# A change to a kernel

A Trainium2 kernel in raw Bass. Each change is traced through the code before it is run; then its result is given, and at the end why.

## The inputs

From the reference program:

~~~python
D_MODEL = 1024
BATCH = 1
SEQ = 1024
DEPTH = 1
DEC_BATCH = 8
DEC_SEQ = 1
PAST_LEN = 256
PAGE_SIZE = 128
N_HEADS = 8
HEAD_DIM = 64
V_DIM = 2 * HEAD_DIM
QK_WIDTH = N_HEADS * 2 * HEAD_DIM
ATTN_WIDTH = N_HEADS * V_DIM
ROPE_THETA = 10000.0
Q_BLOCK = 128
POOL_WINDOWS = (2, 4, 8, 16)
POOL_GROUPS = len(POOL_WINDOWS)
POOL_GROUP_DIM = 128
POOL_WIDTH = POOL_GROUPS * POOL_GROUP_DIM
POOL_OUT_DIM = D_MODEL // POOL_GROUPS
POOL_BUF = max(POOL_WINDOWS) - 1
N_BRANCHES = 2
IN_COLS = 2 * QK_WIDTH + ATTN_WIDTH + POOL_WIDTH + N_BRANCHES * D_MODEL
N_GROUPS = 4
EXPERTS_PER_GROUP = 4
N_EXPERTS = N_GROUPS * EXPERTS_PER_GROUP
TOP_K_IN_GROUP = 2
EXPERT_FF = D_MODEL // 4
LN_EPS = 1e-5
SUBLN_EPS = 1e-5
N_MOD = 6
kernel_name = "hybrid_pool_diffattn_hmoe_decode_step"
~~~

The reference program's inputs, by name, type and shape:

~~~text
x_prompt: float32 [1, 1024, 1024]
x_sample: float32 [8, 1, 1024]
cache_k: float32 [1, 20, 128, 8, 2, 64]
cache_v: float32 [1, 20, 128, 8, 128]
state_pool: float32 [1, 8, 15, 512]
page_table: int32 [8, 2]
c_prompt: float32 [1, 1024]
c_sample: float32 [8, 1024]
w_ada: float32 [1, 1024, 6144]
b_ada: float32 [1, 6144]
w_in: float32 [1, 1024, 5632]
lambda_q1: float32 [1, 64]
lambda_k1: float32 [1, 64]
lambda_q2: float32 [1, 64]
lambda_k2: float32 [1, 64]
subln_g: float32 [1, 128]
w_pool: float32 [1, 4, 128, 256]
pool_scale: float32 [1, 1024]
w_out: float32 [1, 1024, 1024]
ln1_g: float32 [1, 1024]
ln1_b: float32 [1, 1024]
w_group: float32 [1, 1024, 4]
b_group: float32 [1, 4]
w_router: float32 [1, 1024, 16]
b_router: float32 [1, 16]
w_e_gate: float32 [1, 16, 1024, 256]
w_e_up: float32 [1, 16, 1024, 256]
w_e_down: float32 [1, 16, 256, 1024]
ln2_g: float32 [1, 1024]
ln2_b: float32 [1, 1024]
~~~

## The kernel

This version passes the check below. Parts that the changes do not touch are left out, as marked.

~~~python
from contextlib import ExitStack
import numpy as np
import concourse.bass as bass
from concourse import mybir
F32 = mybir.dt.float32
F32R = mybir.dt.float32r
BF16 = mybir.dt.bfloat16
I32 = mybir.dt.int32
U32 = mybir.dt.uint32
ALU = mybir.AluOpType
ACT = mybir.ActivationFunctionType
AX = mybir.AxisListType
P = 128
D = 1024
KC = D // P
SEQ = 1024
NS = 8
T = SEQ + NS
PIECE = T // 3
NT = SEQ // P
# ... lines 21 to 81 left out
    def __init__(self, sem, per, first=0):
        self.sem, self.per, self.first = sem, per, first
    def wait(self, eng, h, k):
        eng.wait_ge(self.sem, h * self.per + (self.first + k + 1))
    def wait_first(self, eng, k):
        eng.wait_ge(self.sem, k + 1)
class Again:
    def __init__(self, sem, last):
        self.sem, self.last = sem, last
    def wait(self, eng, value):
        eng.wait_ge(self.sem, self.last + value)
class Chain:
    def __init__(self, eng, sem):
        self.eng, self.sem, self.base, self.n = eng, sem, 0, 0
# ... lines 96 to 118 left out
def _build(nc, ctx, I, O):
    def sb(name, shape, dt):
        return ctx.enter_context(nc.sbuf_tensor(name, shape, dt))
    def sem(name):
        return ctx.enter_context(nc.semaphore(name))
# ... lines 124 to 148 left out
    ident, ones = const("ident"), const("ones")
# ... lines 150 to 152 left out
    OB = ctx.enter_context(nc.psum_tensor("OB", [P, 512], F32))
# ... lines 154 to 159 left out
    lamt = smp.take(4)
    sublng = smp.take(1)
    pscale = smp.take(8)
    modT = smp.take(144, 16, 9)
# ... lines 164 to 207 left out
    xr = f.take(9 * D, 9, D)
    crow = f.take(D)
    AW = 256
    modrow = [crow[:, D - AW * (b + 1):D - AW * b] for b in range(3)]
    ada_from = f.at - 3 * AW
    badab = [f.take(AW) for _ in range(3)]
    sTc = f.take(72, 8, 9)
    adaw = [f.take(KC * AW, KC, AW) for _ in range(2)]
# ... lines 216 to 221 left out
    hs32 = f.take(64, 8, 8)
    NADA = NMOD * D // AW
    EARLY = 8
    CHUNK = [0, 4, 1, 5, 2, 6, 3, 7] + list(range(EARLY, NADA))
    ABUF = [n % 3 for n in range(EARLY)] + [(n - EARLY) % 3 for n in range(EARLY, NADA)]
    LANES = 4
    LW = AW // LANES
# ... lines 229 to 233 left out
    hT = [r.take(KC * T, KC, T) for _ in range(2)]
    whl = [[r.take(KC * P, KC, P) for _ in range(2)] for _ in range(2)]
# ... lines 236 to 241 left out
    ada_row = sem("ada_row")
    ada_st = [sem(f"ada_st{i}") for i in range(3)]
    cT_done, silu_done, cT_copied = sem("cT_done"), sem("silu_done"), sem("cT_copied")
    modT_done, modT_copied = sem("modT_done"), sem("modT_copied")
    xT_done, h_hi, h_lo, hs_ready = sem("xT_done"), sem("h_hi"), sem("h_lo"), sem("hs_ready")
    h_full = sem("h_full")
    late_copied = sem("late_copied")
    lam_exp = sem("lam_exp")
    lam_sum = sem("lam_sum")
# ... lines 251 to 270 left out
    w_landed = [sem(f"w_landed{i}") for i in range(2)]
    w_hi = Event(sem("w_hi"), 5, 4)
    w_lo = Event(sem("w_lo"), 5, 4)
# ... lines 274 to 299 left out
    q32, k32, v32 = f.take(T), f.take(T), f.take(T)
    assert f.at - 3 * T >= ada_one + KC * AW // 2 - KC * P
    swp = [f.take(PIECE) for _ in range(2)]
    wraw2 = [f.take(KC * P, KC, P) for _ in range(2)]
    wraw = wraw2
    assert f_pool <= f.at - 2 * KC * P and f.at - KC * P <= NF - 1344
# ... lines 306 to 313 left out
    qhl = [r2.take(SEQ) for _ in range(2)]
    khl = [r2.take(SEQ) for _ in range(2)]
    vhl = [r2.take(SEQ, 8, P) for _ in range(2)]
# ... lines 317 to 338 left out
    mt32 = [at(a).rearrange("p (k n) -> p k n", k=KC) for a in (0, 1024, 2064)]
# ... lines 340 to 344 left out
    h2T = at(10968).rearrange("p (k n) -> p k n", k=KC)
# ... lines 346 to 349 left out
    wrgv = f.take(KC * 20, KC, 20)
    brg = f.take(20)
    rlv = f.take(180, 9, 20)
    wrg_wide = [F[:, 21240 + 20 * k:21240 + 20 * k + 32] for k in range(KC)]
    lane_sum, lane_sel = [at(7344 + P * i, P) for i in range(2)], at(7600, 20)
    lane_bank = [OB[:, 256 + P * i:256 + P * i + P] for i in range(2)]
    lanes_ready, lanes_copied = Again(pnT_ready.sem, H), Again(w8_done.sem, H)
    assert f.at <= NF - 18 * SLOT_TILES - P
    r3 = Pool_(R, NR)
    wo = [r3.take(KC * D, KC, D) for _ in range(2)]
    r3.at = 2 * KC * T
    mhl = [[r3.take(D, KC, P) for _ in range(2)] for _ in range(3)]
    WB = [AB[:, :], S[:, 0:1024], S[:, 1024:2048]]
    off3 = resum[:, 0:1]
    TABLES = 13
    def at3(n):
        t = NT if n == 0 else n - 1
        return t, NS if n == 0 else P
    wo_landed = [Again(ld_ada[i], 32 * ABUF.count(i)) for i in range(3)] + [Again(swap_landed[i], 64 * 3 * H) for i in range(2)]
    x3_landed, X3 = pool_st, 16 * 4
    off3_done, norm3_done = Again(comb.sem, 8 * H), Again(wt_hi.sem, 10 * H)
    mb_hi, mb_lo = Again(v_hi.sem, H), Again(bd_done.sem, H)
    wo_hi, wo_lo = sem("wo_hi"), sem("wo_lo")
    tab_landed = sem("tab_landed")
    m_landed = [Again(sem(f"m_landed{i}"), 0) for i in range(2)] + [Again(state_st, 16)]
# ... lines 375 to 410 left out
    r3.at = KC * 512 * 4 + 2 * D * 2
    row_hot = r3.take(18 * P, 18, P)
    r3.at = KC * 512 * 2
# ... lines 414 to 419 left out
    raw_g, raw_u = [[at(a, KC * FF).rearrange("p (k n) -> p k n", k=KC) for a in pair] for pair in ((12000, 0), (14048, 2048))]
# ... lines 421 to 427 left out
    gu = [[r4.take(KC * 512, KC, 512) for _ in range(2)] for _ in range(2)]
    dn = [[r4.take(2 * D, 2, D) for _ in range(2)] for _ in range(2)]
    hg = [[r4.take(D, KC, P) for _ in range(2)] for _ in range(2)]
# ... lines 431 to 443 left out
    f = Pool_(F, NF)
    f.at = 11264
    total5 = [f.take(1) for _ in range(3)]
    nmean5 = [f.take(1) for _ in range(3)]
    square5 = [f.take(1) for _ in range(3)]
    rstd5 = [f.take(1) for _ in range(3)]
    aident = f.take(P)
    assert f.at <= 12000
    f.at = f_tables
    g2b, l2g, l2b = [f.take(D) for _ in range(3)]
    x5_landed = [Again(ld_c, 48), Again(ld_x, 16 * 9), Again(ld_small, 16 * 8)]
    y5_landed = [Again(s_, 16 * (SLOT_TILES // 2)) for s_ in xg_landed] + [Again(sem(f"y5_landed{i}"), 0) for i in range(2, NT + 1)]
    out_st = Again(stT_ready, 1)
    tab5 = sem("tab5")
    mul5, sum5 = Again(h_full, 16), Again(ld_pool, 16)
    square_done, std5, mean_done, total_done = Again(h_hi, 17), Again(h_lo, 16), Again(xT_done, 17), Again(modT_copied, EARLY)
    out_ready, unit5 = Again(ada_done, NADA), Again(uT_copied, 8)
    COLS = (QC, KCOL, VC, GPC, GAC)
    U_CHUNKS = 4
    N_CHUNKS = 5 * H
    def chunk_of(s):
        if s < 3:
            return 0, s
        h, j = divmod(s - 3, 5)
        if h == H - 1:
            return h, 3 + j
        return (h + 1, j) if j < 3 else (h, j)
    def kind(g):
        h, c = chunk_of(g // 3)
        return h, 3 * c + g % 3
    def step_pieces(h, i):
# ... lines 475 to 478 left out
    PBANK = (PB, TB[1])
    UBANK = (TB[1], TB[1], TB[1], Sb[0])
    POOLBANK = (TB[0], OB)
    def late_after(n):
        return [EARLY + 2 + n + (n > 5) + (n > 8) + e for e in range(2 if n in (5, 8) else 1)]
    SQBANK = (Sb[1], Sb[3], TB[0])
    SQLAST = (Sb[2], OB, TB[0])
    LAST = 9 + 15 * (H - 1)
    def chunk_split(eng, s):
        eng.wait_ge(w_hi.sem, U_CHUNKS + s + 1)
        eng.wait_ge(w_lo.sem, U_CHUNKS + s + 1)
# ... lines 490 to 502 left out
    def _(sp):
        with nc.allow_non_contiguous_dma(reason="small tables by feature"):
# ... lines 505 to 507 left out
            def mod_store(n):
                sp.dma_start(mod_d[:, CHUNK[n] * AW:(CHUNK[n] + 1) * AW], modrow[ABUF[n]][0:9, 0:AW]).then_inc(ada_st[ABUF[n]], 16)
            def ada(n):
                b, col = ABUF[n], CHUNK[n] * AW
                if ada_turn(n) > 1:
                    sp.wait_ge(ada_row, max(m for m in range(n) if ABUF[m] == b) + 1)
                if n >= EARLY + 3:
                    mod_store(n - 3)
                sp.dma_start(adaw[b], w_ada[:, :, col:col + AW]).then_inc(ld_ada[b], 16)
                sp.dma_start(badab[b][0:9, 0:AW], I["b_ada"][:, col:col + AW].to_broadcast([9, AW])).then_inc(ld_ada[b], 16)
            ada(0)
            ada(1)
            for t in range(NT):
                sp.dma_start(xr[:, t, :], x_p[t * P:(t + 1) * P, :]).then_inc(ld_x, 16)
                if t == 3:
                    ada(2)
            sp.dma_start(xr[0:NS, NT, :], x_s).then_inc(ld_x, 16)
            for n in range(3, EARLY):
                ada(n)
            sp.dma_start(cossin, I["rope"]).then_inc(ld_small, 16)
            sp.dma_start(sublng, I["subln_g"][0].rearrange("(p o) -> p o", o=1)).then_inc(ld_small, 16)
            sp.dma_start(pscale, I["pool_scale"][0].rearrange("(k p) -> p k", p=P)).then_inc(ld_small, 16)
# ... lines 530 to 540 stand in the diff
                h, c = chunk_of(s)
                chunk_split(sp, s - 2)
# ... lines 543 to 549 stand in the diff
                w_lo.wait_first(sp, g - 2)
                wchunk(UC + g * P, g % 2)
                ada(EARLY + g + 1)
            for n in range(EARLY + 5, NADA):
                ada(n)
                if n == EARLY + 7:
                    sp.dma_start(O[7][0, :, 0:BUF - 1, :], I["state_pool"][0, :, 1:BUF, :]).then_inc(state_st, 16)
                if n == EARLY + 10:
                    chunk(0)
                if n == EARLY + 14:
                    chunk(1)
            for n in range(NADA - 3, NADA):
                sp.wait_ge(ada_row, n + 1)
# ... lines 563 to 567 left out
            def swap(g):
                h, n = kind(g)
                turn = 6 * h + n
                cols = slice((n % 3) * PIECE, (n % 3 + 1) * PIECE)
                dst, src_rows = swp[turn % 2], (q32, k32)[n // 3][:, cols]
# ... lines 573 to 699 left out
            for b in range(3):
                sp.wait_ge(ada_st[b], 16 * ABUF[EARLY:].count(b))
# ... lines 702 to 760 left out
            for t in range(NT + 1):
                out_ready.wait(sp, t + 1)
                sp.dma_start(y_p[t * P:(t + 1) * P, :] if t < NT else y_s, ya[t][0:P if t < NT else NS, :]).then_inc(out_st.sem, 16)
                if t == 2:
                    sp.dma_start(x5[NT][0:NS, :], x1_d[SEQ:T, :]).then_inc(x5_landed[2].sem, 16)
                    sp.dma_start(g2s[0:NS, :], mod_d[1:9, 5 * D:6 * D]).then_inc(tab5, 16)
            out_st.wait(sp, 16 * (NT + 1))
    @block.tensor
    def _(pe):
        mm, tr = nc.tensor.matmul, nc.tensor.transpose
        def mm3(out, w, m, start=True, stop=True):
            mm(out, w[0], m[1], start=start, stop=False)
            mm(out, w[1], m[0], start=False, stop=False)
            return mm(out, w[0], m[0], start=False, stop=stop)
        pe.wait_ge(ld_c, 48)
        pe.wait_ge(silu_done, 1)
        for k in range(KC):
            last = tr(TB[0][:, 9 * k:9 * k + 9], crow[0:9, k * P:(k + 1) * P], ident[0:9, 0:9])
        last.then_inc(cT_done, 1)
        pe.wait_ge(cT_copied, 1)
# ... lines 781 to 787 stand in the diff
            if n:
                pe.wait_ge(modT_copied, n)
            for q in range(2):
                last = tr(OB[:, 9 * q:9 * q + 9], modrow[n % 3][0:9, q * P:(q + 1) * P], ident[0:9, 0:9])
            last.then_inc(modT_done, 1)
        def x_columns(q):
            for m in range(4 * q, 4 * q + 4):
                if m == 0:
                    pe.wait_ge(ld_x, 16 * 9)
                if m >= 2:
                    pe.wait_ge(h_full, m - 1)
                for t in range(4):
                    last = tr(TB[m % 2][:, t * P:(t + 1) * P], xr[:, 4 * (m % 2) + t, (m // 2) * P:(m // 2 + 1) * P], ident)
                last.then_inc(xT_done, 1)
        for n in range(EARLY):
            if n >= 4:
                pe.wait_ge(ada_row, n - 3)
            ada(n, Sb[n % 4])
            if n >= 1:
# ... lines 807 to 812 stand in the diff
            pe.wait_ge(ld_ada[ABUF[n]], 32 * ada_turn(n))
            if n >= EARLY + 2:
                pe.wait_ge(late_copied, n - EARLY - 1)
            bank = Sb[2 + n % 2]
            for k in range(KC):
                for j in range(LANES):
                    last = mm(bank[32 * j:32 * j + 9, 0:LW], sTc[:, k, :], adaw[ABUF[n]][:, k, LW * j:LW * j + LW],
                              start=(k == 0), stop=(k == KC - 1), skip_group_check=True)
# ... lines 821 to 830 stand in the diff
            for k in range(KC):
                mm(bank[:, 0:PIECE], whl[b][0][:, k, :], x[1][:, k, :], start=(k == 0), stop=False)
                mm(bank[:, 0:PIECE], whl[b][0][:, k, :], x[0][:, k, :], start=False, stop=False)
            low()
            for k in range(KC):
                last = mm(bank[:, 0:PIECE], whl[b][1][:, k, :], x[0][:, k, :], start=False, stop=(k == KC - 1))
            return last
        def state_columns():
            pe.wait_ge(ld_pool, 16)
            for g in range(4):
                last = tr(TB[0][:, 120 * g:120 * g + 120], stt[0:120, g * P:(g + 1) * P], ident[0:120, 0:120])
            last.then_inc(stT_ready, 1)
        def turn_u(g):
# ... lines 844 to 846 left out
            tr(UBANK[g][0:BUF, 0:P], ubuf[g % 2][:, 16 + SEQ - BUF:16 + SEQ], ident)
            tr(UBANK[g][0:NS, P:2 * P], ubuf[g % 2][:, 16 + SEQ:16 + T], ident).then_inc(uT_ready, 1)
# ... lines 849 to 858 left out
        for g in range(4):
            w_hi.wait_first(pe, g)
            for s in range(3):
# ... lines 862 to 864 left out
                piece(g % 2, s, Sb[n % 2], lambda: w_lo.wait_first(pe, g)).then_inc(piece_ready.sem, 1)
# ... lines 866 to 874 left out
        def proj(g):
            if g % 3 == 0:
                pe.wait_ge(w_hi.sem, U_CHUNKS + g // 3 + 1)
            if g >= 2:
                copied(pe, g - 2)
            piece(g // 3 % 2, g % 3, PBANK[g % 2],
                  lambda: pe.wait_ge(w_lo.sem, U_CHUNKS + g // 3 + 1) if g % 3 == 0 else None).then_inc(piece_ready.sem, 1)
        def kv_rows(h, n):
# ... lines 883 to 887 left out
            bank = Sb[1 + 2 * (n % 2)]
            if n < 4:
                rows = (k32, v32)[n // 2]
                for t in range(4):
                    last = tr(bank[:, t * P:(t + 1) * P], rows[:, (4 * (n % 2) + t) * P:(4 * (n % 2) + t + 1) * P], ident)
            else:
                tr(bank[0:NS, 0:P], k32[:, SEQ:T], ident)
                last = tr(bank[0:NS, P:2 * P], v32[:, SEQ:T], ident)
            last.then_inc(kt_ready.sem, 1)
        def scores(h, i):
# ... lines 898 to 907 left out
            for a in range(0, L, 512):
                n = min(512, L - a)
                for x, y in ((0, 1), (1, 0), (0, 0)):
                    for m in range(2):
                        half = slice(HD * m, HD * m + HD)
                        mm(S[:, m * SEQ + a:m * SEQ + a + n], qhl[x][half, i * P:(i + 1) * P], khl[y][half, a:a + n],
                           start=(x == 0 and y == 1), stop=(x == 0 and y == 0), skip_group_check=True)
            for m in range(2):
                last = mm(S[:, m * SEQ + i * P:m * SEQ + L], identb[:, :], maskb[:, :], start=False, stop=True, skip_group_check=True)
            last.then_inc(s_ready.sem, 1)
        def turn(h, n):
# ... lines 919 to 934 left out
            for j in range(2):
                for t in range(2):
                    last = tr(TB[0][:, (2 * j + t) * P:(2 * j + t + 1) * P],
                              block_rows(h, 2 * p + t)[:, (2 * g + j) * P:(2 * g + j + 1) * P], ident)
            last.then_inc(t_ready.sem, 1)
        def product(h, n):
# ... lines 941 to 948 left out
            for j in range(2):
                last = mm3(OB[:, 0:256], [v[:, 2 * g + j, :] for v in vhl], [w[:, j, :] for w in wt[n % 2]],
                           start=(g == 0 and j == 0), stop=(g == p and j == 1))
            last.then_inc(pv_done.sem, 1)
        def queries(h):
            kt_copied.wait(pe, h, 4)
            bd_done.wait(pe, h, 0)
            for b in range(2):
                last = mm(Sb[1 + 2 * b], ones, Bd[:, 4 * b:4 * b + 4, :], start=True, stop=True)
            last.then_inc(qbc_ready.sem, 1)
        def squares(h):
# ... lines 960 to 967 left out
            for c in range(3):
                mm((SQBANK if h < H - 1 else SQLAST)[c][:, 0:PIECE], ones, sqr[:, c * PIECE:(c + 1) * PIECE], start=True, stop=True).then_inc(ms_ready.sem, 1)
        def page_rows(h):
            sT_done.wait(pe, h, 0)
            wt_lo.wait(pe, h, 2)
            for j in range(2):
                tr(TB[0][0:16, j * P:(j + 1) * P], sT[:, j, :], ident)
            mm(TB[0][0:16, PAST:PAST + 1], sE[:, :, :], ones[:, 0:1], start=True, stop=True).then_inc(sT_ready.sem, 1)
        def page_columns(h):
            pn_done.wait(pe, h, 0)
            wt_lo.wait(pe, h, 4)
            for j in range(2):
                tr(TB[0][:, j * 16:j * 16 + 16], ps32[0:16, j * P:(j + 1) * P], ident[0:16, 0:16])
            mm(TB[0][0:NS, 32:33], const("sel")[0:16, :], ps32[0:16, PAST:PAST + 1], start=True, stop=True).then_inc(pnT_ready.sem, 1)
        def page_values(h):
# ... lines 983 to 985 left out
            mm(TB[0][0:NS, 0:P], dgw[0:NS, :], vso, start=True, stop=False, skip_group_check=True)
# ... lines 987 to 991 left out
        def sample_columns(h):
            os_copied.wait(pe, h, 0)
            mm(TB[0][:, 0:NS], os32, const("lane"), start=True, stop=True).then_inc(osT_ready.sem, 1)
# ... lines 995 to 1115 left out
        def project(n, q, ks):
# ... lines 1117 to 1121 left out
            for k in ks:
                last = mm3(WB[b][:, 512 * q:512 * q + 512], [m[:, k, :] for m in mhl[b]],
                           [w[:, k, 512 * q:512 * q + 512] for w in wo], start=(k == 0), stop=(k == KC - 1))
            if q == 1 and ks[-1] == KC - 1:
                last.then_inc(wout_ready, 1)
        def turn_rows3(n, c, bank):
# ... lines 1128 to 1130 left out
            if bank is T0:
                pe.wait_ge(h2T_copied, 2 * n + c)
            for k in range(4 * c, 4 * c + 4):
                last = tr(bank[:, (k % 4) * P:(k % 4) * P + rows], h2t[n % 2][0:rows, k * P:(k + 1) * P], ident[0:rows, 0:rows])
            last.then_inc(h2T_ready, 1)
        def router(n):
# ... lines 1137 to 1140 left out
            for r in range(2):
                for j in range(4):
                    last = mm(lane_bank[n % 2][32 * j:32 * j + 32, 0:rows], wrg_wide[4 * r + j], h2T[:, 4 * r + j, 0:rows],
                              start=(r == 0), stop=(r == 1), skip_group_check=True)
            last.then_inc(lanes_ready.sem, 1)
        def logits(n):
            t, rows = at3(n)
            lanes_copied.wait(pe, n + 1)
            mm(OB[0:rows, 20 * t:20 * t + 20], lane_sum[n % 2][:, 0:rows], lane_sel, start=True, stop=True, skip_group_check=True).then_inc(rl_ready, 1)
# ... lines 1150 to 1174 left out
        mm(TB[1][:, 0:160], onesb[:, :], Mb[:, :], start=True, stop=True)
        mm(T0[:, 0:160], trib[:, :], Mb[:, :], start=True, stop=True).then_inc(pos_ready, 1)
        for c in range(2):
            pe.wait_ge(onehots, c + 1)
            for t in range(NT + 1):
                n, rows = 9 * c + t, P if t < NT else NS
                last = mm(OB[:, 0:SLOT_TILES], row_hot[0:rows, n, :], tile_tok[0:rows, n, :], start=(n == 0), stop=(n == 17))
        last.then_inc(idx_ready, 1)
        stage_end(pe, 1)
        def turn_rows(n, b, landed, later):
# ... lines 1185 to 1187 left out
            for k in range(KC):
                last = tr(TB[k // 4][:, (k % 4) * P:(k % 4 + 1) * P], xg[b][:, k * P:(k + 1) * P], ident)
# ... lines 1190 to 1192 left out
        def gate_up(n, b, later):
# ... lines 1194 to 1197 left out
            for q in range(2):
# ... lines 1199 to 1201 left out
                for k in range(4 * q, 4 * q + 4):
                    last = mm3(Sb[b], [x[:, k, :] for x in hg[b]], [w[:, k, :] for w in gu[b]], start=(k == 0), stop=(k == KC - 1))
            last.then_inc(gu_used, 1)
        def turn_act(n, later):
# ... lines 1206 to 1208 left out
            for c in range(2):
                last = tr(PB[:, c * P:(c + 1) * P], av[:, c * P:(c + 1) * P], ident)
# ... lines 1211 to 1223 left out
        def tile4(n, b, landed, before, more=True):
# ... lines 1225 to 1232 left out
        for c in range(2):
            for t in range(NT + 1):
                n, rows = 9 * c + t, P if t < NT else NS
                last = mm(PB[:, 0:SLOT_TILES], row_hot[0:rows, n, :].bitcast(F32), tile_w[0:rows, n, :], start=(n == 0), stop=(n == 17))
# ... lines 1237 to 1249 left out
        for t in range(NT + 1):
            rows = P if t < NT else NS
            bank = WB[t % 3]
            x5_landed[t // 4].wait(pe, 16 * 4 if t < NT else 16)
            if t >= 3:
                square_done.wait(pe, t - 2)
            for q in range(2):
                cols = slice(512 * q, 512 * q + 512)
                mm(bank[0:rows, cols], aident[0:rows, 0:rows], x5[t][0:rows, cols], start=True, stop=False)
            mul5.wait(pe, t + 1)
            for q in range(2):
                cols = slice(512 * q, 512 * q + 512)
                last = mm(bank[0:rows, cols], ident[0:rows, 0:rows], ya[t][0:rows, cols], start=False, stop=True)
            last.then_inc(sum5.sem, 1)
    @block.scalar
    def _(act):
        A = Chain(act, a_chain)
        def sig(ins, event, h, k):
            ins.then_inc(event.sem, 1)
            event.wait(act, h, k)
        def act_(out, in_, func=ACT.Copy, **kw):
            return nc.scalar.activation(out, in_, func, **kw)
        act.wait_ge(ld_c, 48)
        act_(crow[0:9, :], crow[0:9, :], ACT.Silu).then_inc(silu_done, 1)
# ... lines 1274 to 1292 stand in the diff
            if g:
                act.wait_ge(pool_ready, 6 * g)
            act_(wpr[0], wp32[:, g, :]).then_inc(pl_hi, 1)
            act.wait_ge(pooled_done, g + 1)
            act_(plr[0], pooled).then_inc(pl_hi, 1)
        def u_rows(g):
            act.wait_ge(uT_ready, g + 1)
            if g:
                act.wait_ge(u_st, 32 * g)
            act_(upo[0:BUF, :], UBANK[g][0:BUF, 0:P]).then_inc(uT_copied, 1)
            act_(uso[0:NS, :], UBANK[g][0:NS, P:2 * P]).then_inc(uT_copied, 1)
            act.wait_ge(uT_copied, 2 * g + 2)
            act.dma_start(O[4][0, 0, :, g * P:(g + 1) * P], upo[0:BUF, :]).then_inc(u_st, 16)
# ... lines 1306 to 1318 left out
        def late(n):
            act.wait_ge(ada_done, n + 1)
            if n >= EARLY + 3:
                act.wait_ge(ada_st[ABUF[n]], 16 * late_turn(n))
            for j in range(LANES):
                last = act_(modrow[ABUF[n]][0:9, LW * j:LW * j + LW], Sb[2 + n % 2][32 * j:32 * j + 9, 0:LW])
            last.then_inc(late_copied, 1)
        def split(s):
            act.wait_ge(w_landed[s % 2], raw_landed(s))
            if s >= 2:
                ready(act, 3 * (s - 2) + 2)
            act_(whl[s % 2][0], wraw2[s % 2]).then_inc(w_hi.sem, 1)
        def take(g):
            h, n = kind(g)
            cols = slice((n % 3) * PIECE, (n % 3 + 1) * PIECE)
# ... lines 1334 to 1343 left out
            bank = PBANK[g % 2][:, 0:PIECE]
            if n < 9:
                act_((q32, k32, v32)[n // 3][:, cols], bank).then_inc(piece_copied.sem, 1)
            elif n < 12:
# ... lines 1348 to 1355 left out
                act_(gate0[turn % 2] if h < H - 1 else q32[:, cols], bank, ACT.Tanh, scale=0.5).then_inc(piece_copied.sem, 1)
            else:
                act_((gate1 if h < H - 1 else k32)[:, cols], bank, ACT.Tanh, scale=0.5).then_inc(piece_copied.sem, 1)
            if g % 3 == 2 and g // 3 + 2 < N_CHUNKS and g != 8:
                split(g // 3 + 2)
        def rows(h, n):
# ... lines 1362 to 1368 left out
            if n == 0 and h == 0:
                for b in range(3):
                    act.wait_ge(ada_st[b], 16 * ABUF[EARLY:].count(b))
            bank = Sb[1 + 2 * (n % 2)]
            if n < 4:
                act_((kout, vt32)[n // 2][:, 4 * (n % 2):4 * (n % 2) + 4, :], bank.rearrange("p (a b) -> p a b", a=4)).then_inc(kt_copied.sem, 1)
            else:
                act_(kso, bank[0:NS, 0:P])
                act_(vso, bank[0:NS, P:2 * P]).then_inc(kt_copied.sem, 1)
        def operands_qk(h):
# ... lines 1379 to 1381 left out
            act_(qhl[0], q32[:, 0:SEQ], ACT.Copy, scale=SCALE)
            act_(khl[0], k32[:, 0:SEQ]).then_inc(qk_hi.sem, 1)
# ... lines 1384 to 1388 left out
        def exps(h, i):
# ... lines 1390 to 1393 left out
            act_(Pr[:, 0, 0:L], S[:, 0:L], ACT.Exp, bias=nmax[:, 0:1], accum_out=esum[:, 0:1])
            act_(Pr[:, 1, 0:L], S[:, SEQ:SEQ + L], ACT.Exp, bias=nmax[:, 1:2], accum_out=esum[:, 1:2]).then_inc(exp_done.sem, 1)
# ... lines 1396 to 1400 left out
        def outputs(h, p):
# ... lines 1402 to 1404 left out
            act_(O32[:, 256 * p:256 * p + 256], OB[:, 0:256]).then_inc(o_copied.sem, 1)
# ... lines 1406 to 1411 left out
        def inverse_rms(h):
# ... lines 1413 to 1416 left out
            act_(sqr, sqr, ACT.Exp, scale=-0.5).then_inc(rst_done.sem, 1)
        def page_exps(h):
            smx_done.wait(act, h, 0)
            act_(ps32[0:16, 0:PAST + 1], TB[0][0:16, 0:PAST + 1], ACT.Exp, scale=SCALE, bias=snm[0:16, :], accum_out=sss[0:16, :]).then_inc(sexp_done.sem, 1)
# ... lines 1421 to 1425 left out
        def sample_columns(h):
            osT_ready.wait(act, h, 0)
            act_(O32[:, SEQ:T], TB[0][:, 0:NS]).then_inc(osT_copied.sem, 1)
# ... lines 1429 to 1443 left out
        late(EARLY)
        late(EARLY + 1)
        w_split(1)
        for g in range(4):
            if 1 <= g < 3:
                w_split(g + 1)
# ... lines 1450 to 1588 left out
        def columns(n, c, bank):
# ... lines 1590 to 1593 left out
            act_(h2T[:, 4 * c:4 * c + 4, 0:rows], bank[:, :].rearrange("p (a b) -> p a b", a=4)[:, :, 0:rows]).then_inc(h2T_copied, 1)
# ... lines 1595 to 1668 left out
        act_(rt36[0], rt36[1], ACT.Exp).then_inc(route_exp_done, 1)
        act.wait_ge(route_exp, 2)
        act_(r9[2], r9[3], ACT.Exp).then_inc(route_exp_done, 1)
        act.wait_ge(route_exp_done, 2)
        act.wait_ge(h2T_copied, 18)
        def gate_up_hi(n, b, landed):
            act.wait_ge(e_landed[b], landed)
            for q in range(2):
                k = slice(4 * q, 4 * q + 4)
# ... lines 1678 to 1706 left out
        def tile4(n, b, i, before, more=True):
# ... lines 1708 to 1719 left out
        act.wait_ge(wout_ready, NT + 1)
# ... lines 1721 to 1735 left out
        def total(t):
            rows = P if t < NT else NS
            sum5.wait(act, t + 1)
            act_(x5[t][0:rows, :], WB[t % 3][0:rows, :], ACT.Identity, accum_out=total5[t % 3][0:rows, :]).then_inc(total_done.sem, 1)
        def squared(t):
            rows = P if t < NT else NS
            mean_done.wait(act, t + 1)
            act_(WB[t % 3][0:rows, :], x5[t][0:rows, :], ACT.Square, bias=nmean5[t % 3][0:rows, :], accum_out=square5[t % 3][0:rows, :]).then_inc(square_done.sem, 1)
            square_done.wait(act, t + 1)
            act_(rstd5[t % 3][0:rows, :], square5[t % 3][0:rows, :], ACT.Sqrt, scale=1.0 / D, bias=const("eps")[0:rows, :]).then_inc(std5.sem, 1)
        for t in range(NT + 1):
# ... lines 1747 to 1749 left out
        squared(NT)
    @block.vector
    def _(dve):
        V = Chain(dve, v_chain)
        TT, TS, STT = nc.vector.tensor_tensor, nc.vector.tensor_scalar, nc.vector.scalar_tensor_tensor
# ... lines 1755 to 1757 left out
        def mark(ins, semaphore, value):
            ins.then_inc(semaphore, 1)
            dve.wait_ge(semaphore, value)
        def rsum(out, in_):
            return nc.vector.tensor_reduce(out, in_, AX.X, ALU.add)
        def rmax(out, in_):
            return nc.vector.tensor_reduce(out, in_, AX.X, ALU.max)
        dve.wait_ge(ld_c, 48)
        V(nc.vector.tensor_copy(maskb[:, :], const("mask")))
        V(nc.vector.tensor_copy(identb[:, :], ident))
        V(nc.vector.tensor_copy(trib[:, :], const("tri")))
        V(nc.vector.tensor_copy(onesb[:, :], ones))
        dve.wait_ge(cT_done, 1)
        nc.vector.tensor_copy(sTc, TB[0][:, 0:72].rearrange("p (a b) -> p a b", a=8)).then_inc(cT_copied, 1)
        def h_part(m):
            dve.wait_ge(xT_done, m + 1)
            if m >= 2:
                dve.wait_ge(h_lo, m - 1)
# ... lines 1776 to 1782 stand in the diff
            mark(TS(modT[:, 2 * c:2 * c + 2, :], OB[:, 0:18].rearrange("p (a b) -> p a b", a=2), 1.0 if c >= 4 else 0.0, None, ALU.add),
                 modT_copied, n + 1)
        for n in range(EARLY):
            ada_sum(n, Sb[n % 4])
            if n >= 1:
                mod_columns(n - 1)
# ... lines 1789 to 1806 stand in the diff
        V(TT(coef, const("coef_b"), neglam, ALU.mult))
# ... lines 1808 to 1813 stand in the diff
        V(nc.vector.memset(sA[:, 0:16], 0.0))
        V(nc.vector.memset(sB[:, 0:16], 0.0))
        dve.wait_ge(stT_ready, 1)
        mark(nc.vector.tensor_copy(stall, TB[0][:, 0:480].rearrange("p (g n) -> p g n", g=4)), stT_copied, 1)
        def pooled_rows(g, win):
            ub = ubuf[g % 2]
            piece_copied.wait_first(dve, 3 * g + 2)
            cur = ub
            for l in range(g + 1):
                w, dst = 1 << l, (sA, sB)[l % 2]
                V(TT(dst[:, 16:16 + SEQ], cur[:, 16:16 + SEQ], cur[:, 16 - w:16 - w + SEQ], ALU.add))
                cur = dst
            V(TT(cur[:, 16:32], cur[:, 16:32], const("corr")[:, 16 * g:16 * g + 16], ALU.mult))
            V(STT(out=pooled[:, 0:SEQ], in0=cur[:, 16:16 + SEQ], scalar=1.0 / win, in1=ub[:, 16:16 + SEQ], op0=ALU.mult, op1=ALU.subtract))
            V(rsum(ssum, stall[:, g, :].rearrange("p (b r) -> p b r", b=NS)[:, :, 16 - win:BUF]))
            us = ub[:, 16 + SEQ:16 + T]
            V(TT(ssum, ssum, us, ALU.add))
            mark(STT(out=pooled[:, SEQ:T], in0=ssum, scalar=1.0 / win, in1=us, op0=ALU.mult, op1=ALU.subtract), pooled_done, g + 1)
            dve.wait_ge(pl_hi, 2 * g + 1)
            mark(TT(wpr[1], wp32[:, g, :], wpr[0].bitcast(F32), ALU.subtract), pool_split, 2 * g + 1)
            dve.wait_ge(pl_hi, 2 * g + 2)
            mark(TT(plr[1], pooled, plr[0].bitcast(F32), ALU.subtract), pool_split, 2 * g + 2)
        for g, win in enumerate(WIN):
            pooled_rows(g, win)
        def rope(g):
            h, n = kind(g)
            turn = 6 * h + n
            cols = slice((n % 3) * PIECE, (n % 3 + 1) * PIECE)
            rows, other = (q32, k32)[n // 3][:, cols], swp[turn % 2]
            dve.wait_ge(swap_landed[turn % 2], 64 * (turn // 2 + 1))
            V(TT(rows, rows, cosT[:, cols], ALU.mult))
            V(TT(other, other, sinT[:, cols], ALU.mult))
            TT(rows, rows, other, ALU.add).then_inc(piece_rope.sem, 1)
        def operands_qk(h):
            piece_rope.wait(dve, h, 5)
            V(nc.vector.tensor_copy(qs, q32[:, SEQ:T]))
            V(nc.vector.tensor_copy(ks, k32[:, SEQ:T]))
            qk_hi.wait(dve, h, 0)
            V(STT(out=qhl[1], in0=q32[:, 0:SEQ], scalar=SCALE, in1=qhl[0].bitcast(F32), op0=ALU.mult, op1=ALU.subtract))
            TT(khl[1], k32[:, 0:SEQ], khl[0].bitcast(F32), ALU.subtract).then_inc(qk_lo.sem, 1)
        def operands_v(h):
            v_hi.wait(dve, h, 0)
            TT(vhl[1], vt32, vhl[0].bitcast(F32), ALU.subtract).then_inc(v_lo.sem, 1)
        def sample_queries(h):
            if h == 0:
                dve.wait_ge(u_st, 16 * 8)
                for b in range(3):
                    dve.wait_ge(ada_st[b], 16 * ABUF[EARLY:].count(b))
                V(nc.vector.memset(os32, 0.0))
            TT(Bd, ident.rearrange("p (o f) -> p o f", o=1).to_broadcast([P, 8, P]),
               qs.rearrange("p (b o) -> p b o", o=1).to_broadcast([P, 8, P]), ALU.mult).then_inc(bd_done.sem, 1)
        def maxima(h, i):
            L = (i + 1) * P
            s_ready.wait(dve, h, i)
            if i < 4:
                nc.vector.tensor_reduce(nmax[:, 0:1], S[:, 0:L], AX.X, ALU.max, negate=True)
                nc.vector.tensor_reduce(nmax[:, 1:2], S[:, SEQ:SEQ + L], AX.X, ALU.max, negate=True).then_inc(smax.sem, 1)
            else:
                nc.vector.tensor_reduce(nmax, S[:, :].rearrange("p (m n) -> p m n", m=2)[:, :, 0:L], AX.X, ALU.max, negate=True).then_inc(smax.sem, 1)
        def combine(h, i):
# ... lines 1874 to 1886 left out
            STT(out=w, in0=Pr[:, 1, 0:L], scalar=resum[:, 1:2], in1=w, op0=ALU.mult, op1=ALU.add).then_inc(comb.sem, 1)
        def weights(h, n):
            wt_hi.wait(dve, h, n)
            TT(wt[n % 2][1], TB[0][:, :].rearrange("p (a b) -> p a b", a=2), wt[n % 2][0].bitcast(F32), ALU.subtract).then_inc(wt_lo.sem, 1)
# ... lines 1891 to 1914 left out
        def page_columns(h):
# ... lines 1916 to 1920 left out
            TS(dgw[0:NS, :], ident[0:NS, 0:NS], TB[0][0:NS, 32:33], None, ALU.mult).then_inc(w8_done.sem, 1)
        def pool_gate(h, k):
# ... lines 1923 to 1926 left out
            cols = slice(k * PIECE, (k + 1) * PIECE)
            STT(out=poolc[:, cols], in0=gate0[turn % 2] if h < H - 1 else q32[:, cols], scalar=1.0, in1=poolc[:, cols], op0=ALU.add, op1=ALU.mult).then_inc(gate0_used.sem, 1)
        def merge(h):
# ... lines 1930 to 1932 left out
            V(STT(out=O32, in0=gate1 if h < H - 1 else k32, scalar=1.0, in1=O32, op0=ALU.add, op1=ALU.mult))
# ... lines 1934 to 1938 left out
            TT(poolc, poolc, O32, ALU.add).then_inc(merged.sem, 1)
        def tables3():
# ... lines 1941 to 1946 left out
            V(TT(lane_sel, ident[:, 0:20], ident[:, 32:52], ALU.add))
            for j in range(2, 4):
                V(TT(lane_sel, lane_sel, ident[:, 32 * j:32 * j + 20], ALU.add))
            V(TS(sc2b, sc2b, 1.0, None, ALU.add))
            V(TS(sc2s[0:NS, :], sc2s[0:NS, :], 1.0, None, ALU.add))
        def w_out_lo(k):
            dve.wait_ge(wo_hi, k + 1)
            TT(wo[1][:, k, :], wo32[k % 5], wo[0][:, k, :].bitcast(F32), ALU.subtract).then_inc(wo_lo, 1)
        def merged_lo(n):
            b, rows, heads = n % 3, at3(n)[1], 7 if n < 3 else 8
            dve.wait_ge(m_hi, n + 1)
            TT(mhl[b][1][:, 0:heads, 0:rows], mt32[b][:, 0:heads, 0:rows], mhl[b][0][:, 0:heads, 0:rows].bitcast(F32), ALU.subtract)\
                .then_inc(m_lo, 1)
        def last_lo(n):
            t, rows = at3(n)
            mb_hi.wait(dve, n + 1)
            TT(mhl[n][1][:, 7, 0:rows], poolc[:, t * P:t * P + rows], mhl[n][0][:, 7, 0:rows].bitcast(F32), ALU.subtract).then_inc(mb_lo.sem, 1)
# ... lines 1964 to 1967 left out
        def chunk_lo(h, i):
            for g in step_pieces(h, i):
                c = g // 3 + 2
                if g % 3 == 2 and c < N_CHUNKS:
                    if c == 5:
                        dve.wait_ge(w_lo.sem, U_CHUNKS + 5)
                    dve.wait_ge(w_landed[c % 2], raw_landed(c))
                    dve.wait_ge(w_hi.sem, U_CHUNKS + c + 1)
                    TT(whl[c % 2][1], wraw2[c % 2], whl[c % 2][0].bitcast(F32), ALU.subtract).then_inc(w_lo.sem, 1)
# ... lines 1977 to 2100 left out
        V(TT(rlv[:, 0:NT, :], OB[:, 0:20 * NT].rearrange("p (t n) -> p t n", t=NT),
             brg.rearrange("p (o n) -> p o n", o=1).to_broadcast([P, NT, 20]), ALU.add))
        V(TT(rlv[0:NS, NT, :], OB[0:NS, 20 * NT:20 * NT + 20], brg[0:NS, :], ALU.add))
# ... lines 2104 to 2114 left out
        mark(TT(rt36[1], gl, bc(r9[0], 4), ALU.subtract), route_exp, 1)
# ... lines 2116 to 2121 left out
        V(STT(out=esel, in0=oh1, scalar=-BIG, in1=esel, op0=ALU.mult, op1=ALU.add))
        first_max(esel, r9[3], slotf[:, :, 0:4], oh2)
        mark(TT(r9[3], r9[3], r9[2], ALU.subtract), route_exp, 2)
        for M, oh in ((M14, oh1), (M24, oh2)):
            V(TT(M, hg44, oh.rearrange("p t (o e) -> p t o e", o=1).to_broadcast([P, 9, 4, 4]), ALU.mult))
        V(TT(M12, M1, M2, ALU.add))
        mark(TT(Mb[:, :].rearrange("p (e j) -> p j e", e=16)[:, 1:10, :], M12, bc(const("valid"), 16), ALU.mult), m_mask, 1)
# ... lines 2129 to 2131 left out
        V(scan(pref, segs, TB[1][:, 0:160], 0.0, ALU.mult, ALU.add))
        by_expert = pref.rearrange("p (e j) -> p e j", e=16)
        V(TS(cnti[:, :], by_expert[:, :, 9:10].rearrange("p e o -> p (e o)"), float(P - 1), float(P), ALU.add, ALU.max))
        V(TS(cnti[:, :], cnti[:, :], 7, 7, ALU.arith_shift_right, ALU.logical_shift_left))
        V(nc.vector.tensor_copy(cnt, cnti[:, :]))
        V(scan(base[:, 1:NE + 1], cnt, cnt, 0.0, ALU.add, ALU.max))
        V(TT(slotf, T0[:, 0:160].rearrange("p (e j) -> p j e", e=16)[:, 1:10, :], pref.rearrange("p (e j) -> p j e", e=16)[:, 0:9, :], ALU.add))
        V(TT(slotf, slotf, base[:, 0:16].rearrange("p (o e) -> p o e", o=1).to_broadcast([P, 9, 16]), ALU.add))
# ... lines 2140 to 2146 left out
        V(TT(slotb, slot2, slotr, ALU.subtract))
# ... lines 2148 to 2151 left out
        for c in range(2):
            half = slice(9 * c, 9 * c + 9)
            V(TT(row_hot[:, half, :], row_ids.rearrange("p (o r) -> p o r", o=1).to_broadcast([P, 9, P]),
                 slot_r[:, half, :].to_broadcast([P, 9, P]), ALU.is_equal))
            mark(TT(tile_tok[:, half, :], tile_hot[:, half, :].bitcast(F32), tokens, ALU.mult), onehots, c + 1)
        dve.wait_ge(route_exp_done, 2)
        V(rsum(r9[0], rt36[0]))
        V(TS(r9[3], r9[2], 1.0, None, ALU.add))
# ... lines 2160 to 2164 left out
        mark(nc.vector.tensor_copy(idxs[:, :], OB[:, 0:SLOT_TILES]), slots_done, 1)
# ... lines 2166 to 2172 left out
        def gate_lo(n, b):
            for q in range(2):
                k = slice(4 * q, 4 * q + 4)
                dve.wait_ge(g_hi, n * 4 + (2 * q + 1))
                TT(gu[b][1][:, k, 0:FF], raw_g[b][:, k, :], gu[b][0][:, k, 0:FF].bitcast(F32), ALU.subtract).then_inc(g_lo, 1)
                dve.wait_ge(g_hi, n * 4 + (2 * q + 2))
                TT(gu[b][1][:, k, FF:2 * FF], raw_u[b][:, k, :], gu[b][0][:, k, FF:2 * FF].bitcast(F32), ALU.subtract).then_inc(u_lo, 1)
# ... lines 2180 to 2184 left out
        def act_lo(n):
            dve.wait_ge(avT_hi, n + 1)
            TT(aT[1], PB[:, 0:FF].rearrange("p (a b) -> p a b", a=2), aT[0].bitcast(F32), ALU.subtract).then_inc(avT_lo, 1)
        def rows_lo(n, b):
            for q in range(2):
                dve.wait_ge(hg_hi, n * 2 + (q + 1))
                TT(hg[b][1][:, 4 * q:4 * q + 4, :], TB[q][:, :].rearrange("p (a b) -> p a b", a=4),
                   hg[b][0][:, 4 * q:4 * q + 4, :].bitcast(F32), ALU.subtract).then_inc(hg_lo, 1)
        def down_lo(n, b):
            for c in range(2):
                dve.wait_ge(dn_hi, n * 2 + (c + 1))
                TT(dn[b][1][:, c, :], raw_d[b][:, c, :], dn[b][0][:, c, :].bitcast(F32), ALU.subtract).then_inc(dn_lo, 1)
        def tile4(n, b, before, more=True):
# ... lines 2198 to 2207 left out
        mark(nc.vector.tensor_copy(wslot[:, :], PB[:, 0:SLOT_TILES]), ws_copied, 1)
# ... lines 2209 to 2218 left out
        TS(aident, ident, ALPHA, None, ALU.mult).then_inc(unit5.sem, 1)
        dve.wait_ge(tab5, 48)
        V(TS(g2b, g2b, 1.0, None, ALU.add))
        def gated5(t):
            rows, y, g2 = P if t < NT else NS, ya[t], g2b if t < NT else g2s
            y = y[0:rows, :]
            y5_landed[t].wait(dve, 32)
            if t < 2:
                V(TT(y, y, yb[t], ALU.add))
            if t == NT:
                dve.wait_ge(tab5, 64)
                V(TS(g2s[0:NS, :], g2s[0:NS, :], 1.0, None, ALU.add))
            TT(y, y, g2[0:rows, :], ALU.mult).then_inc(mul5.sem, 1)
        def mean5(t):
            rows = P if t < NT else NS
            total_done.wait(dve, t + 1)
            TS(nmean5[t % 3][0:rows, :], total5[t % 3][0:rows, :], -1.0 / D, None, ALU.mult).then_inc(mean_done.sem, 1)
        def affine5(t):
            rows = P if t < NT else NS
            x, r = x5[t][0:rows, :], rstd5[t % 3][0:rows, :]
            std5.wait(dve, t + 1)
            V(STT(out=x, in0=x, scalar=nmean5[t % 3][0:rows, :], in1=l2g[0:rows, :], op0=ALU.add, op1=ALU.mult))
            V(nc.vector.reciprocal(r, r))
            STT(out=ya[t][0:rows, :], in0=x, scalar=r, in1=l2b[0:rows, :], op0=ALU.mult, op1=ALU.add).then_inc(out_ready.sem, 1)
        for t in range(NT + 3):
            if t <= NT:
                gated5(t)
            if 1 <= t <= NT + 1:
                mean5(t - 1)
            if t >= 2:
# ... lines 2249 to 2263 stand in the diff
            b = ABUF[n]
            pool.wait_ge(late_copied, n - EARLY + 1)
            pool.wait_ge(ld_ada[b], 32 * ada_turn(n))
            nc.gpsimd.tensor_tensor(modrow[b][0:9, 0:AW], modrow[b][0:9, 0:AW], badab[b][0:9, 0:AW], ALU.add).then_inc(ada_row, 1)
        def chunk_rest(c):
            pool.wait_ge(w_landed[c % 2], raw_landed(c))
            pool.wait_ge(w_hi.sem, U_CHUNKS + c + 1)
            nc.gpsimd.tensor_tensor(whl[c % 2][1], wraw2[c % 2], whl[c % 2][0].bitcast(F32), ALU.subtract).then_inc(w_lo.sem, 1)
        late(EARLY)
        late(EARLY + 1)
        w_rest(1)
        for n in range(12):
            if n in (3, 6):
                w_rest(n // 3 + 1)
# ... lines 2278 to 2299 left out
        def gather5(t, c, dst, **kw):
            rows = P if t < NT else NS
# ... lines 2302 to 2309 left out
        for t in range(2, NT + 1):
            y5_landed[t].wait(pool, 16)
            gather5(t, 1, ya[t], compute_op=ALU.add)
            if t + 3 <= NT:
                if t + 3 == NT - 1:
                    mul5.wait(pool, 2)
                if t + 3 == NT:
# ... lines 2317 to 2322 left out
OUTS = [(1, SEQ, D), (NS, 1, D), (1, 1, SEQ, H, 2, HD), (1, 1, SEQ, H, P), (1, 1, BUF, 512),
        (1, NS, 1, H, 2, HD), (1, NS, 1, H, P), (1, NS, BUF, 512)]
def kernel(**inputs):
# ... lines 2326 to 2330 left out
    for name in INS + ["cst", "rope"]:
        a = np.ascontiguousarray(cst if name == "cst" else rope if name == "rope" else inputs[name])
        arrays[f"in_{name}"] = a
        ins[name] = nc.dram_tensor(f"in_{name}", a.shape, mybir.dt.from_np(a.dtype), kind="ExternalInput").ap()
# ... lines 2335 to 2338 left out
~~~

## The check

Each version is built for the chip and then run in the instruction-level simulator with its race detector on. The run must end, and the outputs must be finite and agree with the reference within bounds. A version can fail by a data race, a semaphore race, a deadlock, NaN or inf, wrong values, a read of memory that it has not written, or a refusal by the build. The simulator fills memory that was never written with NaN and refuses most reads of bytes that still belong to an earlier tile.

## Change 1, to the kernel above

~~~diff
--- before.py
+++ after.py
@@ -530,11 +530,12 @@
             sp.dma_start(pt[:, :], I["page_table"].rearrange("b j -> (b j)").rearrange("(o n) -> o n", o=1)).then_inc(ld_small, 16)
             for m, name in enumerate(("lambda_q1", "lambda_k1", "lambda_q2", "lambda_k2")):
                 sp.dma_start(lamv[:, m, :], I[name].to_broadcast([P, 64])).then_inc(ld_small, 16)
-            ada(EARLY)
-            ada(EARLY + 1)
             def wchunk(col, b):
                 sp.dma_start(wraw[b], w_in[:, :, bass.ds(col, P)]).then_inc(w_landed[b], 16)
             wchunk(UC, 0)
+            ada(EARLY)
+            ada(EARLY + 1)
+            ada(EARLY + 2)
             sp.wait_ge(ld_small, 16 * 8)
             stage_end(sp, 0)
             def chunk(s):
@@ -543,7 +544,6 @@
                 sp.dma_start(wraw2[s % 2], w_in[:, :, COLS[c] + h * P:COLS[c] + (h + 1) * P]).then_inc(w_landed[s % 2], 16)
             sp.dma_start(stt[0:120, :], I["state_pool"][0].rearrange("b r c -> (b r) c")).then_inc(ld_pool, 16)
             wchunk(UC + P, 1)
-            ada(EARLY + 2)
             sp.dma_start(wp32, I["w_pool"][0].rearrange("g p n -> p g n")).then_inc(wp_landed, 16)
             for g in range(2, 4):
                 w_hi.wait_first(sp, g - 2)
@@ -781,7 +781,9 @@
         def ada(n, bank):
             pe.wait_ge(ld_ada[ABUF[n]], 32 * ada_turn(n))
             for k in range(KC):
-                last = mm(bank[0:9, 0:AW], sTc[:, k, :], adaw[ABUF[n]][:, k, :], start=(k == 0), stop=(k == KC - 1))
+                for j in range(LANES):
+                    last = mm(bank[32 * j:32 * j + 9, 0:LW], sTc[:, k, :], adaw[ABUF[n]][:, k, LW * j:LW * j + LW],
+                              start=(k == 0), stop=(k == KC - 1), skip_group_check=True)
             last.then_inc(ada_done, 1)
         def modulation(n):
             pe.wait_ge(ada_row, n + 1)
@@ -807,6 +809,10 @@
                 modulation(n - 1)
             if n >= 2 and n % 2 == 0:
                 x_columns(n // 2 - 1)
+            if n == 4:
+                for k in range(KC):
+                    last = tr(OB[:, 64 + NS * k:64 + NS * k + NS], xr[0:NS, NT, k * P:(k + 1) * P], ident[0:NS, 0:NS])
+                last.then_inc(cT_done, 1)
         modulation(EARLY - 1)
         x_columns(EARLY // 2 - 1)
         def late(n):
@@ -821,10 +827,6 @@
             last.then_inc(ada_done, 1)
         late(EARLY)
         late(EARLY + 1)
-        pe.wait_ge(modT_copied, 8)
-        for k in range(KC):
-            last = tr(OB[:, NS * k:NS * k + NS], xr[0:NS, NT, k * P:(k + 1) * P], ident[0:NS, 0:NS])
-        last.then_inc(xT_done, 1)
         stage_end(pe, 0)
         def piece(b, s, bank, low):
             x = [t[:, :, s * PIECE:(s + 1) * PIECE] for t in hT]
@@ -1274,19 +1276,20 @@
         def h_hi_part(m):
             act.wait_ge(h_full, m + 1)
             act_(hT[0][:, m // 2, 512 * (m % 2):512 * (m % 2) + 512], h32[m % 2]).then_inc(h_hi, 1)
-        for m in range(16):
-            h_hi_part(m)
-        act.wait_ge(hs_ready, 1)
-        act_(hT[0][:, :, SEQ:T], hs32).then_inc(h_hi, 1)
-        act.wait_ge(lam_sum, 1)
-        act_(lamt[:, 0:2], lamt[:, 2:4], ACT.Exp).then_inc(lam_exp, 1)
-        act.wait_ge(h_hi, 17)
         def w_split(g):
             act.wait_ge(w_landed[g % 2], 16 * (g // 2 + 1))
             if g >= 2:
                 piece_ready.wait_first(act, 3 * (g - 2) + 2)
             act_(whl[g % 2][0], wraw[g % 2]).then_inc(w_hi.sem, 1)
-        w_split(0)
+        for m in range(16):
+            h_hi_part(m)
+            if m == 11:
+                act.wait_ge(lam_sum, 1)
+                act_(lamt[:, 0:2], lamt[:, 2:4], ACT.Exp).then_inc(lam_exp, 1)
+                w_split(0)
+        act.wait_ge(hs_ready, 1)
+        act_(hT[0][:, :, SEQ:T], hs32).then_inc(h_hi, 1)
+        act.wait_ge(h_hi, 17)
         stage_end(act, 0)
         def pool_operands(g):
             act.wait_ge(wp_landed, 16)
@@ -1776,7 +1779,10 @@
             mark(TS(h32[m % 2], TB[m % 2][:, :], modT[:, 8 + m // 2, 0:1], modT[:, m // 2, 0:1], ALU.mult, ALU.add), h_full, m + 1)
         def ada_sum(n, bank):
             dve.wait_ge(ada_done, n + 1)
-            mark(TT(modrow[ABUF[n]][0:9, 0:AW], bank[0:9, 0:AW], badab[ABUF[n]][0:9, 0:AW], ALU.add), ada_row, n + 1)
+            for j in range(LANES):
+                cols = slice(LW * j, LW * j + LW)
+                last = TT(modrow[ABUF[n]][0:9, cols], bank[32 * j:32 * j + 9, 0:LW], badab[ABUF[n]][0:9, cols], ALU.add)
+            mark(last, ada_row, n + 1)
         def mod_columns(n):
             c = CHUNK[n]
             dve.wait_ge(modT_done, n + 1)
@@ -1789,18 +1795,16 @@
             if n >= 2 and n % 2 == 0:
                 for m in range(2 * n - 4, 2 * n):
                     h_part(m)
-        mod_columns(EARLY - 1)
-        for m in range(12, 16):
-            h_part(m)
-        dve.wait_ge(xT_done, 17)
-        V(TT(hs32, OB[:, 0:64].rearrange("p (k b) -> p k b", k=8), modT[:, 8:16, 1:9], ALU.mult))
-        mark(TT(hs32, hs32, modT[:, 0:8, 1:9], ALU.add), hs_ready, 1)
-        dve.wait_ge(h_hi, 17)
-        V(TT(hT[1][:, :, SEQ:T], hs32, hT[0][:, :, SEQ:T].bitcast(F32), ALU.subtract))
         dve.wait_ge(ld_small, 16 * 8)
         V(TT(lamv[:, 0, :], lamv[:, 0, :], lamv[:, 1, :], ALU.mult))
         V(TT(lamv[:, 1, :], lamv[:, 2, :], lamv[:, 3, :], ALU.mult))
         mark(rsum(lamt[:, 2:4], lamv[:, 0:2, :]), lam_sum, 1)
+        mod_columns(EARLY - 1)
+        dve.wait_ge(cT_done, 2)
+        V(TT(hs32, OB[:, 64:128].rearrange("p (k b) -> p k b", k=8), modT[:, 8:16, 1:9], ALU.mult))
+        for m in range(12, 16):
+            h_part(m)
+        mark(TT(hs32, hs32, modT[:, 0:8, 1:9], ALU.add), hs_ready, 1)
         dve.wait_ge(lam_exp, 1)
         V(TT(neglam, lamt[:, 1:2], lamt[:, 0:1], ALU.subtract))
         V(TS(neglam, neglam, LAM_INIT, None, ALU.subtract))
@@ -1808,6 +1812,8 @@
         V(TT(coef, coef, const("coef_a"), ALU.add))
         V(TS(sublng, sublng, (1.0 - LAM_INIT) * 0.5, None, ALU.mult))
         V(TS(pscale, pscale, 0.5, None, ALU.mult))
+        dve.wait_ge(h_hi, 17)
+        V(TT(hT[1][:, :, SEQ:T], hs32, hT[0][:, :, SEQ:T].bitcast(F32), ALU.subtract))
         stage_end(dve, 0)
         V(nc.vector.memset(ubuf[0][:, 0:16], 0.0))
         V(nc.vector.memset(ubuf[1][:, 0:16], 0.0))
@@ -2249,15 +2255,16 @@
                 affine5(t - 2)
     @block.gpsimd
     def _(pool):
+        def w_rest(g):
+            pool.wait_ge(w_landed[g % 2], 16 * (g // 2 + 1))
+            w_hi.wait_first(pool, g)
+            nc.gpsimd.tensor_tensor(whl[g % 2][1], wraw[g % 2], whl[g % 2][0].bitcast(F32), ALU.subtract).then_inc(w_lo.sem, 1)
         for m in range(16):
             cols = slice(512 * (m % 2), 512 * (m % 2) + 512)
             pool.wait_ge(h_hi, m + 1)
             nc.gpsimd.tensor_tensor(hT[1][:, m // 2, cols], h32[m % 2], hT[0][:, m // 2, cols].bitcast(F32), ALU.subtract).then_inc(h_lo, 1)
-        def w_rest(g):
-            pool.wait_ge(w_landed[g % 2], 16 * (g // 2 + 1))
-            w_hi.wait_first(pool, g)
-            nc.gpsimd.tensor_tensor(whl[g % 2][1], wraw[g % 2], whl[g % 2][0].bitcast(F32), ALU.subtract).then_inc(w_lo.sem, 1)
-        w_rest(0)
+            if m == 11:
+                w_rest(0)
         pool.wait_ge(h_lo, 16)
         stage_end(pool, 0)
         def late(n):
~~~

### Trace

1. The hunks, in order.
- sp: `wchunk(UC, 0)` moves ahead of `ada(EARLY)`. `ada(EARLY + 2)` moves ahead of the `ld_small` wait and `stage_end`. Touched: wraw[0], adaw/badab 0 to 2, w_landed[0], ld_ada.
- PE `ada`: 4 lanes of 9 rows by LW=64 in Sb[n%4].
- PE: sample-row transposes move to n == 4, into OB[:, 64:128], and increment cT_done. The late block into OB[:, 0:64], with its `modT_copied` wait and its `then_inc(xT_done, 1)`, goes.
- ACT: lambda exp and `w_split(0)` go to m == 11.
- DVE `ada_sum`: four lane adds.
- DVE tail: lambda work first, hs32 product waits cT_done 2, the hT[1] sample columns come last.
- Pool: `w_rest(0)` after m == 11.

2. sp order. ABUF is [0,1,2,0,1,2,0,1], then 0,1,2 for n = 8, 9, 10. `ada(8)` waits ada_row >= 7, `ada(9)` >= 8, and `ada(10)` >= 6 (m=5). Each value is reached after PE read the old adaw and DVE read the old badab. n=10 is below EARLY+3=11, so no store is issued. Can the earlier wchunk overwrite live bytes? In the old order wraw[0] was loaded once ada_row was 8, while xr, h32, hs32, sTc and the adaw buffers were still needed, so it shares nothing with those. Some allocation lines are left out; the printed ones show no overlap.

3. Lane matmuls. Trip n=0: for k=0..7 and j=0..3, output `bank[32 * j:32 * j + 9, 0:LW]`, moving columns 64j..64j+63. Do the four starts in one bank clear one another? The Trainium skill's PSUM page makes the zero region bank × 32-partition quadrant, and the lanes sit in four quadrants, so no. Middle trip n=4 reuses Sb[0] after `pe.wait_ge(ada_row, n - 3)`, which is 1. Last trip n=7 uses Sb[3] after ada_row >= 4. Then late(8) on Sb[2] waits ld_ada[0], whose load followed ada_row 7, so ada_sum(6) has read it. Closed.

4. `ada_sum`: inputs are PSUM at partition 32j and badab in SBUF at 0; output is SBUF at 0. Is the pair legal? The Trainium skill's VectorE page restricts pairs of SBUF inputs in different quadrants and permits one PSUM input, so this is not the forbidden pair. Lane j lands in columns 64j..64j+63, matching the matmul. Only the last add increments ada_row; the three before it are on the same FIFO engine and write disjoint columns. At n=3 modrow[0] is rewritten after mod_columns(0) saw modT_done 1, so PE has finished reading it.

5. Transposes at n == 4. Is xr row block NT present? x_columns(0) already waited `ld_x, 16 * 9`. Can DVE still be reading OB for mod_columns(3)? x_columns(1) ends with m=7 waiting h_full >= 6, which comes from h_part(5), placed after mod_columns(3) in DVE's n=4 trip, and that read is marked and waited. Thus no bank conflict. modulation(4) next waits modT_copied 4.

6. Does OB[:, 64:128] survive to the hs32 product? modulation(4..7) write OB[:, 0:18] only; starts clear bits, not data. DVE reads after mod_columns(7), whose modT_done 8 means PE's OB work is over. Chunks 4 to 7 of modT are then in place. cT_done goes 1, then 2, both from PE in order; DVE waits 1, then 2. Closed.

7. ACT, Pool and DVE around m == 11: is there a cycle? ACT waits lam_sum after h_hi_part(11). DVE reaches lam_sum after ada_sum(7) and mod_columns(6), which need PE ada(7), modulation(6) and h_full up to 10 for x_columns(2); none needs ACT past m=11. Pool gives h_lo=12 before waiting w_hi 1 and w_landed[0]=16, already issued. h_part(12) needs h_lo 11, h_part(13) needs 12, and h_part(14) needs 13, which arrives after w_rest(0). hs_ready follows h_part(15), and ACT then raises h_hi to 17, on which DVE waits for the hT[1] columns. No cycle.

8. Counts of reused semaphores. h_full ends at 16, h_hi at 17, h_lo at 16, modT_copied at 8; these match `Again(h_full, 16)`, `Again(h_hi, 17)`, `Again(h_lo, 16)` and `Again(modT_copied, EARLY)`. What of xT_done? x_columns gives 16 increments. The seventeenth was the removed `last.then_inc(xT_done, 1)`; the new block increments cT_done. Yet the unchanged line reads `mean_done, total_done = Again(xT_done, 17), Again(modT_copied, EARLY)`. The old total 16+1=17 agreed with that constant, so the printed increments account for it fully. The new total is 16.

9. Consequence in the last stage. `mean5(t)` increments mean_done.sem, so after it xT_done is 16+t+1 = 17+t. `squared(t)` runs `mean_done.wait(act, t + 1)`, i.e. xT_done >= 18+t. First trip t=0: needs 18, mean5(0) gives 17, so mean5(1) must come as well. mean5(1) needs total(1) on ACT. The ACT loop lines that interleave total and squared are left out. If total(1) precedes squared(0), the wait is met a trip late; if not, ACT stops there.
Middle trip t=4: needs 22, supplied only by mean5(5). Last trip: the printed `squared(NT)` with t=8 needs 26. DVE issues mean5 for t=0..8, nine increments, so the top value is 16+9=25. That wait can never be met.

10. Who hangs: ACT sits in squared(8), square_done and std5 never reach their ninth, `affine5(8)` waits std5 9, out_ready lacks its ninth, and sp's output loop stops at t=8. Could the late waits cause a race first? They ask for more than before, so ordering is only stronger.

11. Weighing: the lane rewrite, the OB placement and the reordered w_split close. The missing seventeenth xT_done increment leaves a wait for 26 against a maximum of 25 on every schedule. The forecast is a hang in the final normalisation stage. The mixed-partition operand of `ada_sum` is the only lesser doubt, for a build refusal.

Verdict before the run: it deadlocks (chance of passing: 3 in 100).

### Result

The version deadlocked.

~~~text
DeadlockException: Deadlock detected!
simulate(): machine quiescent with 11 timeline(s) still parked — deadlock:
  The program has branches, so an instruction said to be still to come may never run.
  Core 0: ACT is stuck at I-12212 (Activation, kernel.py:1273): xT_done (Sem121) is 25 and must be >= 26. Everything found on this core that adds to it has run; DVE I-15004 (TensorScalarPtr, kernel.py:2241) is the last in program order.
  Core 0: PL is stuck at I-15370 (EventSemaphore, just after kernel.py:2309): barrier_Pool_Activation_PE_DVE_SP_gather (Sem96) is 1 and must be >= 4. ACT I-15361 (Drain, just after kernel.py:1273) would add 1, but comes 3 instructions after I-12212, where ACT is stuck; 2 more instructions would add to it.
  Core 0: DVE is stuck at I-15012 (TensorScalarPtr, kernel.py:2246): h_lo (Sem123) is 24 and must be >= 25. ACT I-12214 (Activation, kernel.py:1273) would add 1, but comes 1 instruction after I-12212, where ACT is stuck.
~~~

## Trying a fix

Steps 8 to 10 found this. ACT's xT_done wait at 25 against 26 is `squared(NT)` asking 17 + 9 after 16 + 9 increments; DVE's h_lo at 24 against 25 is the missing ninth std5. The base in `Again(xT_done, 17)` must become 16.

~~~diff
--- before.py
+++ after.py
@@ -457,5 +457,5 @@
     tab5 = sem("tab5")
     mul5, sum5 = Again(h_full, 16), Again(ld_pool, 16)
-    square_done, std5, mean_done, total_done = Again(h_hi, 17), Again(h_lo, 16), Again(xT_done, 17), Again(modT_copied, EARLY)
+    square_done, std5, mean_done, total_done = Again(h_hi, 17), Again(h_lo, 16), Again(xT_done, 16), Again(modT_copied, EARLY)
     out_ready, unit5 = Again(ada_done, NADA), Again(uT_copied, 8)
     COLS = (QC, KCOL, VC, GPC, GAC)
~~~

With base 16, `squared(t)` waits for 17 + t, which `mean5(t)` supplies, and the last wait asks 25 against a total of 25. The first sixteen increments come from `x_columns`, long before this stage. The remaining risk is a left-out line that reuses `cT_done`, now ending at 2, or wrong values that the hang hid. The failing run reached the last tile of the final stage, so the first seems unlikely; it says nothing of wrong values. Chance of passing: 93 in 100.

The patched version passed the check.

The passing run confirms the base of 16: every wait in `squared` is met again and the outputs are right, though the patched version was not run on a chip. The patch cures the fault and gives up no part of the change and no overlap. The other place to mend is the new block at `if n == 4:`, which could raise `xT_done` again, but `x_columns` shares that count, so its later values and DVE's waits on them would shift.

## Why change 1 failed

The rule is the code's own arithmetic: `Again(sem, last)` waits for `last + value`, so `last` must equal what the earlier stage leaves on the semaphore. Before the change, the sample-row transposes supplied the seventeenth increment that the base counted.

A chip would be harmed too: no instruction could raise the semaphore further. The Trainium skill's page on debugging hangs lists unsatisfiable semaphore waits as a cause of a hang. Not run on hardware.

The trace in hindsight. The forecast was right. Steps 8 and 9 decided it, and they hold. Step 10 named the waits that follow from ACT's stop, and the message bears it out for DVE.

Step 9 left the interleaving of `total` and `squared` open. The stop at 25 shows that the loop got as far as `squared(8)`, each earlier wait having been met one `mean5` late. Step 2's overlap argument rested partly on left-out allocations. The lesser doubt about the lane operands of `ada_sum` is settled for the build and the simulator: the patched version keeps those lines. The simulator settles nothing about them on a chip.

To carry over. When a change moves or drops an increment of a semaphore that a later stage reuses through a fixed base such as `Again(xT_done, 17)`, recount the first stage's total and compare it with that base.
